# A change to a kernel

A Trainium2 kernel in raw Bass. Each change is traced through the code before it is run; then its result is given, and at the end why.

## The inputs

From the reference program:

~~~python
D_MODEL = 1024
BATCH = 1
SEQ = 512
DEPTH = 2
DEC_BATCH = 1
DEC_SEQ = 32
PAST_LEN = 512
CHUNK = 64
BAND_CHUNKS = 8
WINDOW_A = BAND_CHUNKS * CHUNK
HA = 8
DHA = 64
HB = 4
DHB = 64
HC = 4
DHC = 128
N_MEM = 256
REL_CLIP = 128
D_FF = 2816
QBLOCK = 128
D_MIX = HA * DHA + HB * 2 * DHB
D_IN = 3 * HA * DHA + 3 * HB * 2 * DHB
EPS = 1e-6
NEG_INF = -1e30
kernel_name = 'streaming_hybrid_band_diff_encoder'
_drawn_inputs = setup_inputs
def setup_inputs(seed: int = 0) -> dict:
    key = jax.random.key(seed)
    ks = jax.random.split(key, 21)
    def nrm(k, shape, scale):
        return jax.random.normal(k, shape, jnp.float32) * scale
    wa = min(WINDOW_A, PAST_LEN)
    return {
        'x_prompt': nrm(ks[0], (BATCH, SEQ, D_MODEL), 1.0),
        'x_sample': nrm(ks[1], (DEC_BATCH, DEC_SEQ, D_MODEL), 1.0),
        'mem_prompt': nrm(ks[2], (BATCH, N_MEM, D_MODEL), 1.0),
        'cache_a_k': nrm(ks[3], (DEPTH, DEC_BATCH, wa, HA, DHA), 1.0),
        'cache_a_v': nrm(ks[4], (DEPTH, DEC_BATCH, wa, HA, DHA), 1.0),
        'cache_b_k': nrm(ks[5], (DEPTH, DEC_BATCH, PAST_LEN, HB, 2, DHB), 1.0),
        'cache_b_v': nrm(ks[6], (DEPTH, DEC_BATCH, PAST_LEN, HB, 2 * DHB), 1.0),
        'cache_mem_k': nrm(ks[7], (DEPTH, DEC_BATCH, N_MEM, HC, DHC), 1.0),
        'cache_mem_v': nrm(ks[8], (DEPTH, DEC_BATCH, N_MEM, HC, DHC), 1.0),
        'norm_g': 1.0 + nrm(ks[9], (DEPTH, 8, D_MODEL), 0.05),
        'w_ffn_gu': nrm(ks[10], (DEPTH, 2, D_MODEL, 2 * D_FF), D_MODEL ** -0.5),
        'w_ffn_dn': nrm(ks[11], (DEPTH, 2, D_FF, D_MODEL), D_FF ** -0.5),
        'w_in': nrm(ks[12], (DEPTH, D_MODEL, D_IN), D_MODEL ** -0.5),
        'rel_bias': nrm(ks[13], (DEPTH, HA, 2 * REL_CLIP + 1), 0.1),
        'diff_lambda': nrm(ks[14], (DEPTH, 4, DHB), 0.1),
        'subln_g': 1.0 + nrm(ks[15], (DEPTH, 2 * DHB), 0.05),
        'w_out': nrm(ks[16], (DEPTH, D_MIX, D_MODEL), D_MIX ** -0.5),
        'mem_norm_g': 1.0 + nrm(ks[17], (DEPTH, D_MODEL), 0.05),
        'w_cq': nrm(ks[18], (DEPTH, D_MODEL, HC * DHC), D_MODEL ** -0.5),
        'w_ckv': nrm(ks[19], (DEPTH, D_MODEL, 2 * HC * DHC), D_MODEL ** -0.5),
        'w_co': nrm(ks[20], (DEPTH, HC * DHC, D_MODEL), (HC * DHC) ** -0.5),
    }
def setup_inputs(seed=0):
    import zlib
    import numpy as np
    out = dict(_drawn_inputs(seed))
    spreads = {}
    factors = {'rel_bias': 5.054}
    for name, (base, spread) in spreads.items():
        noise = np.random.default_rng([zlib.crc32(name.encode()), seed]).standard_normal(out[name].shape)
        drawn = base * np.exp(spread * noise) if base else spread * noise
        out[name] = __import__('jax').numpy.asarray(drawn.astype(out[name].dtype))
    for name, factor in factors.items():
        out[name] = (out[name] * factor).astype(out[name].dtype)
    return out
~~~

## The kernel

This version passes the check below. Parts that the changes do not touch are left out, as marked.

~~~python
import math
import numpy as np
import concourse.bass as bass
import concourse.mybir as mybir
F32 = mybir.dt.float32
F32R = mybir.dt.float32r
ACT = mybir.ActivationFunctionType
ALU = mybir.AluOpType
AX = mybir.AxisListType
DEPTH, D, DFF = 2, 1024, 2816
SEQ, SAMPLE, NMEM, PAST = 512, 32, 256, 512
T = SEQ + SAMPLE
H = T // 2
KD = D // 128
# ... lines 15 to 21 left out
GU, DN, IN, OUT, CKV, CQ, CO = 22, 8, 12, 4, 4, 2, 2
AT_IN = GU + DN
# ... lines 24 to 26 left out
AT_CO = AT_CQ + CQ
AT_FFN = [0, AT_CO + CO]
PAIRS = AT_FFN[1] + GU + DN
DNB = KF // 2
# ... lines 31 to 156 left out
def build(nc, x_prompt, x_sample, mem_prompt, cache_a_k, cache_a_v, cache_b_k, cache_b_v,
# ... lines 158 to 161 left out
    at = [(16512 + 31) // 32 * 32]
    def place(name, shape, dtype=F32, offset=None):
        size = int(np.prod(shape[1:])) * 4
        if offset is None:
            offset = at[0]
            at[0] += (size + 31) // 32 * 32
        return nc.alloc_sbuf_tensor_at(name, shape, dtype, offset=offset)
# ... lines 169 to 175 left out
    y_ffn = place("y_ffn", [128, KD, T], offset=u_lo_at)
    w_raw = place("w_raw", [128, 2, DNB * 128])
    w_hi = place("w_hi", [128, 2, DNB * 128], F32R)
    w_lo = place("w_lo", [128, 2, DNB * 128], F32R)
    square = place("square", [128, 2, T])
    sumsq = place("sumsq", [128, T])
    r_pre_at = at[0]
# ... lines 183 to 199 left out
    masktile_at = at[0]
# ... lines 201 to 208 left out
    headinv = place("headinv", [128, 4 * (NT + 1)])
    q_stack = place("q_stack", [128, 4, 2 * SAMPLE])
    dist = place("dist", [128, TABW])
    arena = at[0]
# ... lines 213 to 218 stand in the diff
    qk = place("qk", [128, 16, T])
    v_nat_at = at[0]
    v_nat = place("v_nat", [128, NT + 1, 1024])
    fresh_at = at[0]
    fresh = place("fresh", [128, 2, T])
    kc_t_at = at[0]
    kc_t = place("kc_t", [128, 4, PAST])
    kc_nat_at = at[0]
    kc_nat = place("kc_nat", [128, 2, 512])
    vc_at = at[0]
    vc = place("vc", [128, 4, 512])
    table = place("table", [128, 2, TABW])
    k_nat_at = at[0]
# ... lines 232 to 236 left out
    y_mix = place("y_mix", [128, KD, T], offset=arena)
    qc = place("qc", [128, 4, T], offset=arena + KD * T * 4)
    mem = place("mem", [128, 2, D], offset=arena + (KD + 4) * T * 4)
    m_hi = place("m_hi", [128, KD, NMEM], F32R, offset=v_nat_at)
    m_lo = place("m_lo", [128, KD, NMEM], F32R, offset=v_nat_at + KD * NMEM * 4)
    mk_t = place("mk_t", [128, 4, NMEM], offset=v_nat_at + 2 * KD * NMEM * 4)
    mv_t = place("mv_t", [128, 2, NMEM], offset=fresh_at)
    cmk_t = place("cmk_t", [128, 4, NMEM], offset=kc_t_at)
    mk_nat = place("mk_nat", [128, 2, 512], offset=kc_t_at + 4 * NMEM * 4)
    cmk_nat = place("cmk_nat", [128, 2, 512], offset=kc_nat_at)
    mv_nat = place("mv_nat", [128, 2, 512], offset=vc_at)
    cmv = place("cmv", [128, 2, 512], offset=vc_at + 4096)
    memsquare = place("memsquare", [128, D], offset=k_nat_at)
# ... lines 250 to 255 stand in the diff
    SQ = (sq_gu, sq_in, sq_cq, sq_gu)
    x_nat = place("x_nat", [128, NT + 1, D], offset=arena)
    gains_nat = place("gains_nat", [18, D], offset=arena + 24576)
    sub_nat = place("sub_nat", [DEPTH, 128], offset=arena + 28672)
    lam_in = place("lam_in", [128, DEPTH, 4, 64], offset=arena + 29696)
    lam_prod = place("lam_prod", [128, 64], offset=arena + 32768)
    lam_dot = place("lam_dot", [128, 2 * DEPTH], offset=arena + 33280)
    lam_exp = place("lam_exp", [128, 2 * DEPTH], offset=arena + 33536)
    bias_in = place("bias_in", [16, 257], offset=arena + 34816)
    bias_rev = place("bias_rev", [16, 767], offset=arena + 104448)
    masktile = place("masktile", [64, 64], offset=masktile_at)
    y_nat = place("y_nat", [128, 2, D], offset=arena)
    psum = nc.alloc_psum_tensor("psum", [128, 8, 512], F32)
# ... lines 269 to 273 left out
    w_loaded = [sem(f"w_loaded{s}") for s in range(2)]
    w_hi_ready, w_lo_ready, chunk_done = sem("w_hi_ready"), sem("w_lo_ready"), sem("chunk_done")
# ... lines 276 to 278 left out
    rev_ready, rev_stored, tab_made, tab_masked = sem("rev_ready"), sem("rev_stored"), sem("tab_made"), sem("tab_masked")
# ... lines 280 to 323 left out
    def slot_ap(slot, rows, n, start=0):
# ... lines 325 to 332 left out
    def w_blocks(ring, slot, n=8):
        return ring[:, slot, 0:n * 128]
# ... lines 335 to 353 left out
        slot = h % 4
# ... lines 355 to 367 left out
    def _(sp):
        def load(pair, slot, src, first=False, n=8):
            if not first:
                sp.wait_ge(w_hi_ready, 2 * pair + slot - 1)
                sp.wait_ge(w_lo_ready, 2 * pair + slot - 1)
                settled(sp)
            blocks = w_blocks(w_raw, slot, n).rearrange("p (k n) -> p k n", k=src.shape[1])
            sp.dma_start(blocks, src).then_inc(w_loaded[slot], 16)
# ... lines 376 to 390 left out
        def tiles(base, w, pairs, start=0):
# ... lines 392 to 395 left out
        def load_cache_keys(l, g, k):
            slot = k if g == 0 else k % 2
            if g:
                sp.wait_ge(slot_ready, l * TOTAL["use"] + CACHE_USES[k if k < 2 else 4 + k - 2] + 1)
            sp.dma_start(key_tile(slot), k_cache[g][l][bass.ds(k * 128, 128), :]).then_inc(kc_loaded[slot], 16)
        def load_table(l, h):
            if h >= 4:
                sp.wait_ge(biased, l * TOTAL["biased"] + LAST_BIASED["A", h - 4])
            sp.dma_start(prompt_table(h), tab_dram[l * 8 + h, :, 128:TABW]).then_inc(tab_loaded[h % 4], 16)
        def load_stack_table(l, g):
            if g:
                sp.wait_ge(biased, l * TOTAL["biased"] + STACKS[0]["scores"][0]["biased"] + 1)
            for j in range(STACK):
                sp.dma_start(stack_table[SAMPLE * j:SAMPLE * j + SAMPLE, :], tab_dram[l * 8 + STACK * g + j, 0:SAMPLE, 0:T]
                             ).then_inc(stack_loaded, 16)
        for s in range(2):
            load(0, s, w_gu_v[0][:, :, s * DFF:s * DFF + 128], first=True)
        for l in range(DEPTH):
            base = l * PAIRS
# ... lines 415 to 421 stand in the diff
            sp.dma_start(vc[:, :, :], v_cache[0][l].rearrange("(k p) n -> p k n", p=128)).then_inc(vc_loaded, 16)
            load_table(l, 0)
            load_table(l, 1)
            tiles(base + AT_IN, w_in_v[l], IN, 2)
            pair(base + AT_OUT, w_out_v[l], 0)
            sp.wait_ge(fresh_ready, l * 24 + 24)
            sp.wait_ge(fresh_turned, l * 16 + 16)
            sp.wait_ge(qk_kept, l * 16 + 16)
# ... lines 430 to 442 left out
            sp.wait_ge(values_done, l * TOTAL["unit"] + STACKS[1]["unit"] + 1)
            sp.dma_start(vc[:, :, :], v_cache[1][l].rearrange("(k p) n -> p k n", p=128)).then_inc(vc_loaded, 16)
            sp.wait_ge(values_done, l * TOTAL["unit"] + OWN_COUNT["unit"])
            sp.wait_ge(v_stored, l * 64 + 64)
            sp.dma_start(mem[:, :, :], mem_prompt.rearrange("b (k p) d -> p (b k) d", p=128)).then_inc(mem_loaded, 16)
            sp.dma_start(cmk_nat[:, :, :], fl(cache_mem_k)[l].rearrange("(k p) n -> p k n", p=128)).then_inc(cmk_loaded, 16)
            sp.dma_start(cmv[:, :, :], fl(cache_mem_v)[l].rearrange("(k p) n -> p k n", p=128)).then_inc(cmv_loaded, 16)
# ... lines 450 to 461 left out
    def _(pool):
# ... lines 463 to 480 left out
        pool.dma_start(rev_dram[:, 0:767], bias_rev[:, :]).then_inc(rev_stored, 16)
        pool.wait_ge(rev_stored, 16)
# ... lines 483 to 524 left out
        pool.wait_ge(k_stored, 64 * DEPTH)
        pool.wait_ge(v_stored, 64 * DEPTH)
        pool.wait_ge(mem_stored, 32 * DEPTH)
    @block.tensor
    def _(pe):
# ... lines 530 to 532 left out
        def sweeps(pair, slot, bank, inputs, blocks, first, last, half=None, hook=None):
            n = len(blocks)
            pe.wait_ge(w_hi_ready, 2 * pair + slot + 1)
            for i in range(2 * n):
                if hook and i % 3 == 0:
                    hook(i // 3)
                b, low = divmod(i, 2)
                term(w_hi, slot, b, bank, inputs(blocks[b])[low], first and i == 0, False, half)
            pe.wait_ge(w_lo_ready, 2 * pair + slot + 1)
# ... lines 542 to 547 left out
        def term(weight, slot, b, bank, xs, start, stop, half=None):
# ... lines 549 to 554 left out
        def product(slot, b, bank, xs, start, stop, half=None):
# ... lines 556 to 559 left out
        def token_sums(sums, half, bank, col):
            for i, start in enumerate(GROUPS):
                t = half * H + start
                mm = pe.matmul(psum[:, bank, col + i:col + i + 1], sums[:, t:t + 128], ones[:, 0:1], start=True, stop=True)
# ... lines 564 to 579 left out
            token_sums(sumx, 0, bank, 0)
            token_sums(sumx, 1, bank, 3).then_inc(x_norm, 1)
        def spread_x(q, half, bank):
            pe.wait_ge(x_inverse, q + 1)
# ... lines 584 to 593 stand in the diff
            def sweep(slot, half, weight, part, ks=range(KD), last=False):
                for k in ks:
                    mm = one(slot, half, weight, part, k, last)
# ... lines 597 to 638 stand in the diff
        def h_in(k):
            return h_hi[:, k, :], h_lo[:, k, :]
        def ffn(l, f):
            q = 4 * l + 3 * f
            n = 2 * l + f
            st = 3 * f
            base = l * PAIRS + AT_FFN[f]
            def tile(pair, bank, local):
                for s in range(2):
                    pe.wait_ge((gate_scaled, up_scaled)[s], n * KF + local - 1)
                    sweeps(pair, s, bank + 2 * s, u_in, range(KD), True, True).then_inc(chunk_done, 1)
            late_norms(base, q)
            sweeps(base + 1, 0, 4, u_in, range(KD), True, True).then_inc(chunk_done, 1)
# ... lines 652 to 659 left out
            sweeps(base + 1, 1, 6, u_in, range(KD), True, True, 1).then_inc(chunk_done, 1)
# ... lines 661 to 679 left out
            sweeps(pair, 0, 2, h_in, range(DNB), True, False, 1, early).then_inc(chunk_done, 1)
            sweeps(pair, 1, 2, h_in, range(DNB, KF), False, True, 1).then_inc(chunk_done, 1)
# ... lines 682 to 687 left out
        def down(l, st, n, pair, parity, m):
            if not (isinstance(m, int) and m < 2):
                pe.wait_ge(y_ready, l * Y_AT[4] + Y_AT[st] + m - 1)
            sweeps(pair, 0, 2 * parity, h_in, range(DNB), True, False).then_inc(chunk_done, 1)
            pe.wait_ge(h_lo_ready, (n + 1) * KF)
            sweeps(pair, 1, 2 * parity, h_in, range(DNB, KF), False, True).then_inc(chunk_done, 1)
        def early_out(l):
            pair = l * PAIRS + AT_OUT
            pe.wait_ge(split_lo, l * TOTAL["split"] + 4)
            for m in range(2):
# ... lines 698 to 701 left out
                pe.wait_ge(w_lo_ready, 2 * pair + m + 1)
# ... lines 703 to 708 left out
        def early_cross(l):
            pe.wait_ge(w_lo_ready, 2 * (l * PAIRS + AT_CO) + 1)
# ... lines 711 to 713 left out
        def attention(l, steps):
            for step in steps:
                for it in step["uses"]:
# ... lines 717 to 719 left out
                    if it["use"] == "cache":
# ... lines 721 to 731 left out
                        for m in range(4):
                            mm = turn(bank_ap(bank, 128, 128, m * 128), src[:, m * 128:(m + 1) * 128])
                    elif it["use"] == "out":
# ... lines 735 to 747 left out
                        for i in range(NT if stacked else NT + 1):
                            mm = turn(bank_ap(bank, 128, rows_of(i), i * 128),
                                      o_nat[0:rows_of(i), it["tile"] % 4, i, :])
                        for half in range(2 if stacked else 0):
                            j = 2 * (it["tile"] % 2) + half
                            frames = slice(SAMPLE * j, SAMPLE * j + SAMPLE)
                            mm = pe.matmul(flat[64 * half:64 * half + 64, bank * 512 + SEQ:bank * 512 + T],
                                           o_nat[frames, it["tile"], NT, 64 * half:64 * half + 64], ident[frames, frames],
                                           start=True, stop=True)
                    else:
                        mm = score(l, it, bank)
                    mm.then_inc(slot_ready, 1)
                    if it["use"] == "out" and it["tile"] >= 5:
                        late_out(l, it["tile"] - 1)
                for u in step["turn"]:
# ... lines 763 to 774 left out
                    if u["stacked"] == "new":
                        mm = turn(psum[0:SAMPLE, 4 + ub, 0:rows], p[0:rows, PAST:PAST + SAMPLE])
                    else:
                        if u["stacked"]:
                            n = PAST
                        for k in range((n + 127) // 128):
                            keys = min(128, n - k * 128)
                            mm = turn(psum[0:keys, 4 + ub, k * rows:(k + 1) * rows], p[0:rows, k * 128:k * 128 + keys])
                    mm.then_inc(turned, 1)
                for u in step["value"]:
                    ub, rows, h = u["unit"] % 2, rows_in(u), u["h"]
                    pe.wait_ge(turned_kept, l * TOTAL["turned"] + u["turned"])
                    if u["stacked"] == "new":
                        g = h // STACK
                        mm = pe.matmul(psum[:, 7 - ub, 0:256], turned_home(u)[0:SAMPLE, 0:128],
# ... lines 790 to 795 left out
                    if u["stacked"]:
                        g = h // STACK
                        pe.wait_ge(vc_loaded, l * 32 + 16)
                        for k in range(4):
                            mm = pe.matmul(psum[:, 6 + ub, 0:256], turned_home(u)[:, k * 128:(k + 1) * 128],
# ... lines 801 to 813 left out
                    for k in range(tiles):
# ... lines 815 to 822 left out
                        mm = pe.matmul(psum[0:rows, 6 + ub, 0:128],
# ... lines 824 to 826 left out
        def score(l, it, bank):
# ... lines 828 to 836 left out
            if u["stacked"]:
# ... lines 838 to 843 left out
                for half in range(2):
                    tile = h // 2 + half
                    out = flat[64 * half:64 * half + 64, bank * 512:bank * 512 + T]
                    mm = pe.matmul(out[:, PAST:T], q_stack[:, tile, :], qk[:, 4 + tile, SEQ:T], start=True, stop=True)
# ... lines 848 to 864 left out
        for k in range(KD):
            if k >= 2:
                pe.wait_ge(x_ready, k - 1)
            for i in range(NT + 1):
                mm = turn(slot_ap(k % 2, 128, rows_of(i), i * 128),
                          x_nat[0:rows_of(i), i, k * 128:(k + 1) * 128])
            mm.then_inc(x_turned, 1)
        pe.wait_ge(x_ready, KD)
        pe.wait_ge(setup_vals, 5)
        for l in range(DEPTH):
            base = l * PAIRS
            ffn(l, 0)
            def turn_fresh(g, m):
# ... lines 878 to 882 left out
                for i in range(NT + 1):
                    mm = turn(flat[0:rows_of(i), 2048 + par * 1024 + i * 128:2048 + par * 1024 + i * 128 + 128],
                              fresh[:, par, i * 128:i * 128 + rows_of(i)])
                mm.then_inc(fresh_turned, 1)
# ... lines 887 to 893 left out
            for g in range(2):
                for m in range(12):
# ... lines 896 to 899 left out
                    elif g or m >= 2:
                        sweeps(base + AT_IN + g * 6 + m // 2, m % 2, in_bank(g, m), u_in, range(KD), True, True,
                               hook=norms if (g, m) == (0, 2) else None).then_inc(chunk_done, 1)
# ... lines 903 to 911 left out
            for m in range(KD):
                if m >= 4:
                    pe.wait_ge(y_ready, y_count(l, 1, m - 2))
                if m in (5, 6):
                    pe.wait_ge(mem_normed, l * 2 + 2)
                    for k in range(4 * (m - 5), 4 * (m - 4)):
                        if k >= 4:
                            pe.wait_ge(m_lo_ready, l * 8 + k - 3)
                        for i in range(2):
                            mm = turn(psum[:, 4 + k % 4, i * 128:(i + 1) * 128], mem[:, i, k * 128:(k + 1) * 128])
                        mm.then_inc(mem_turned, 1)
                if m >= 2:
                    pe.wait_ge(w_lo_ready, 2 * (base + AT_OUT) + m + 1)
                for k in range(0 if m >= 2 else KD - 1, KD):
                    product(m % 2, k, OUT_BANK[m], u_in(k), k == 0, k == KD - 1)
                pe_last[0].then_inc(chunk_done, 1)
# ... lines 928 to 933 left out
            for m in range(KD + 1):
                if m < KD:
                    if m >= 2:
                        pe.wait_ge(kv_kept, l * 8 + m - 1)
                    sweeps(base + AT_CKV + m // 2, m % 2, m % 2, lambda k: (m_hi[:, k, :], m_lo[:, k, :]), range(KD),
                           True, True, hook=memory_norms if m == 0 else None).then_inc(chunk_done, 1)
# ... lines 940 to 942 left out
                if m >= 1:
# ... lines 944 to 948 left out
                    for i in range(2):
                        mm = turn(psum[:, 2 + t % 2, i * 128:(i + 1) * 128], src[:, i * 128:(i + 1) * 128])
                    mm.then_inc(kv_turned, 1)
# ... lines 952 to 958 left out
            for m in range(2, 4):
# ... lines 960 to 963 left out
                sweeps(base + AT_CQ + 1, m % 2, CQ_BANK[m], u_in, range(KD), True, True,
                       hook=spreads if m == 2 else None).then_inc(chunk_done, 1)
# ... lines 966 to 968 left out
            def cross_out(m, half=None):
                j, t = divmod(m, 2)
                pe.wait_ge(w_lo_ready, 2 * (base + AT_CO) + j + 1)
                for k in range(0 if m else 3, 4):
                    product(j % 2, 2 * k + t, CO_BANK[m], u_in(k), k == 0, k == 3, half)
                if t and half != 0:
                    pe_last[0].then_inc(chunk_done, 1)
# ... lines 976 to 994 left out
        for i in range(NT + 1):
            pe.wait_ge(x_ready, 32 * DEPTH + (4 if i < 2 else 8))
            if i >= 2:
                pe.wait_ge(y_kept, i - 1)
            for k in range(KD):
                mm = turn(slot_ap(i % 2, rows_of(i), 128, k * 128), x[:, k, i * 128:i * 128 + rows_of(i)])
            mm.then_inc(y_turned, 1)
    @block.scalar
    def _(act):
        def copy(out, src, scale=1.0):
            return act.activation(out, src, ACT.Copy, scale=scale)
        def cut_hi(pair, slot, first=False, n=8):
            act.wait_ge(w_loaded[slot], 16 * (pair + 1))
# ... lines 1008 to 1013 stand in the diff
            if m >= 2:
                before = (m - 2, half) if (m - 2, half) in PIECES[st] else (m - 2, None)
                act.wait_ge(y_summed, s_count(l, st, piece_of(st, *before)))
            if half is None:
                src, sq, dst = banks(bank), two(square[:, m % 2, :]), two(y[:, m, :])
            else:
                src, sq, dst = psum[:, bank + half, 0:H], square[:, m % 2, cols], y[:, m, cols]
            act.activation(sq, src, ACT.Square).then_inc(y_squared, 1)
            act.activation(dst, src, ACT.Copy, scale=gains[:, m, post:post + 1]).then_inc(y_ready, 1)
        def root_of_y(l, st, half):
            act.wait_ge(y_norm, 8 * l + 2 * st + half + 1)
            act.activation(root_y[:, 3 * half:3 * half + 3], psum[:, 4 + half, 0:3], ACT.Sqrt, bias=eps[:, :], scale=1.0 / D
                           ).then_inc(y_root, 1)
        def root_of_x(q, bank):
            act.wait_ge(x_norm, q + 1)
            act.activation(root_x[:, :], psum[:, bank, 0:6], ACT.Sqrt, bias=eps[:, :], scale=1.0 / D).then_inc(x_root, 1)
        def keep_r(q, half, bank):
            act.wait_ge(x_spread, 2 * q + half + 1)
            copy(r_pre[:, half_of(half)], psum[:, bank, 0:H]).then_inc(r_pre_kept, 1)
        def high(q, half, k, gain):
            act.wait_ge(x_ready, 8 * q + (4 * half + k // 2 + 1 if q else k + 1))
            cols = half_of(half)
            act.activation(u_hi[:, k, cols], x[:, k, cols], ACT.Copy, scale=gains[:, k, gain:gain + 1]).then_inc(u_hi_ready, 1)
        def square_x(q, half, p):
            act.wait_ge(x_ready, 8 * q + (4 * half + p + 1 if q else 2 * p + 2))
            cols = half_of(half)
# ... lines 1040 to 1052 stand in the diff
            for p in range(4):
                square_x(q, 0, p)
# ... lines 1055 to 1064 stand in the diff
            base = l * PAIRS + AT_FFN[f]
            def tile(pair, parity, local, n_next=8, first=False):
                if not first:
                    cut_hi(pair + 1, 0, n=n_next)
                act.wait_ge(gate_scaled, n * KF + local + 1)
                act.activation(gate[:, parity, :], gate[:, parity, :], ACT.Silu).then_inc(gate_silu, 1)
                if not first:
                    cut_hi(pair + 1, 1, n=n_next)
                act.wait_ge(hidden, n * KF + local + 1)
                copy(tile_of(h_hi, local), up[:, parity, :]).then_inc(h_hi_ready, 1)
# ... lines 1075 to 1079 left out
            with act.Fori(1, GU // 2 - 1) as j:
                for s in range(2):
                    tile(base + 2 * j + s, s, 2 * j + s)
            tile(base + GU - 2, 0, GU - 2)
            tile(base + GU - 1, 1, GU - 1, n_next=DNB)
            warm(ACT.Sqrt)
            for m in range(DN - 1):
                cut_hi(base + GU + m + 1, 0, n=DNB)
# ... lines 1088 to 1104 stand in the diff
                root_of_y(l, st, 1)
        def attention(l, steps, between=()):
            for t, step in enumerate(steps):
                if t in between:
                    between[t]()
                for u in step["turn"]:
# ... lines 1111 to 1115 left out
                    if u["stacked"] == "new":
                        copy(home[0:SAMPLE, 0:rows], psum[0:SAMPLE, 4 + ub, 0:rows]).then_inc(turned_kept, 1)
# ... lines 1118 to 1121 left out
                    copy(home[:, 0:full], psum[:, 4 + ub, 0:full]).then_inc(turned_kept, 1)
# ... lines 1123 to 1158 left out
        def out_high(l, it):
            tile = it["tile"]
            act.wait_ge(slot_ready, l * TOTAL["use"] + it["use_no"] + 1)
            copy(u_hi[:, tile, :], bank_ap(it["bank"], 128, T), scale=sub_gain[:, :] if tile >= 4 else 1.0).then_inc(split_hi, 1)
        def scale_table(l, h):
            act.wait_ge(biased, l * TOTAL["biased"] + (LAST_BIASED["A", 4 + h] if h < 2 else LAST_BIASED["B", h - 2]))
            copy(table[:, h % 2, :], dist[:, :], scale=-SLOPES[h]).then_inc(tab_scaled, 1)
# ... lines 1166 to 1171 left out
        act.wait_ge(lam_dots, 2 * DEPTH)
# ... lines 1173 to 1175 left out
        for half in range(2):
# ... lines 1177 to 1182 left out
        for l in range(DEPTH):
# ... lines 1184 to 1186 left out
            for g in range(2):
                for m in range(12):
# ... lines 1189 to 1194 left out
                    if m < 8:
                        act.wait_ge(fresh_ready, l * 24 + g * 12 + m + 1)
                        copy(qk[:, g * 8 + m, :], fresh[:, m % 2, :], scale=0.125 if m < 4 else 1.0).then_inc(qk_kept, 1)
# ... lines 1198 to 1203 left out
            for m in range(KD):
# ... lines 1205 to 1212 left out
                if m in (5, 6):
                    for k in range(4 * (m - 5), 4 * (m - 4)):
                        act.wait_ge(mem_turned, l * 8 + k + 1)
                        act.activation(m_hi[:, k, :], psum[:, 4 + k % 4, 0:NMEM], ACT.Copy, scale=gains[:, k, 9:10]).then_inc(m_hi_ready, 1)
                act.wait_ge(chunk_done, 2 * (base + AT_OUT) + m + 1)
# ... lines 1218 to 1221 left out
            def keep_memory(t):
                act.wait_ge(kv_turned, l * 8 + t + 1)
                dst = (mk_nat if t < 4 else mv_nat)[:, :, (t % 4) * 128:(t % 4 + 1) * 128]
                copy(dst, psum[:, 2 + t % 2, 0:NMEM].rearrange("p (i n) -> p i n", i=2)).then_inc(kv_nat, 1)
# ... lines 1226 to 1244 left out
            crossed = base + AT_CO
            def keep_cross(p):
                m, half = CO_PIECES[p]
                if half is None or half == 1:
                    if m % 2:
                        act.wait_ge(chunk_done, 2 * crossed + m // 2 + 1)
                    else:
                        act.wait_ge(cross_tile, l * 8 + (m // 2 + 1 if half is None else 6 + (m - 4) // 2 + 1))
# ... lines 1253 to 1255 left out
            for j in range(2):
                keep_cross(2 * j)
                keep_cross(2 * j + 1)
# ... lines 1259 to 1272 stand in the diff
            act.wait_ge(y_kept, i + 1)
            dst = y_prompt[0, i * 128:(i + 1) * 128, :] if i < NT else y_sample[0]
            act.dma_start(dst, y_nat[0:rows_of(i), i % 2, :]).then_inc(y_stored[i % 2], 16)
# ... lines 1276 to 1278 left out
    def _(dve):
        def stt(out, a, scalar, b, op0, op1):
            return dve.scalar_tensor_tensor(out=out, in0=a, scalar=scalar, in1=b, op0=op0, op1=op1)
        def cut_lo(pair, slot, n=8):
# ... lines 1283 to 1288 stand in the diff
                return
            cols = half_of(half)
            dve.wait_ge(y_squared, y_count(l, st, p))
# ... lines 1292 to 1295 left out
        def recip_y(l, st, half):
            dve.wait_ge(y_root, 8 * l + 2 * st + half + 1)
            dve.reciprocal(inv_y[:, 3 * half:3 * half + 3], root_y[:, 3 * half:3 * half + 3]).then_inc(y_inverse, 1)
        def low(q, half, k, gain):
            cols = half_of(half)
            dve.wait_ge(u_hi_ready, 16 * q + 8 * half + k + 1)
            stt(u_lo[:, k, cols], x[:, k, cols], gains[:, k, gain:gain + 1], u_hi[:, k, cols].bitcast(F32),
                ALU.mult, ALU.subtract).then_inc(u_lo_ready, 1)
        def update_half(l, st, y, half, gain, between=None, later=None):
            q = 4 * l + st + 1
            cols = half_of(half)
            r = psum[:, R_BANK + half, 0:H].rearrange("p (o n) -> p o n", o=1).broadcast_to([128, 2, H])
            dve.wait_ge(y_spread, 8 * l + 2 * st + half + 1)
            for p in range(4):
                part = y[:, 2 * p:2 * p + 2, cols]
                dve.tensor_tensor(part, part, r, ALU.mult).then_inc(y_normed, 1)
                dve.wait_ge(y_normed, 8 * (q - 1) + 4 * half + p + 1)
                into = x[:, 2 * p:2 * p + 2, cols]
# ... lines 1314 to 1325 stand in the diff
            dve.wait_ge(x_squared, 8 * q + 4 * half + 4)
            dve.tensor_tensor(s[:, 0:4, cols], s[:, 0:4, cols], s[:, 4:8, cols], ALU.add).then_inc(x_summed, 1)
        def sum_x(q, half):
# ... lines 1329 to 1333 left out
            dve.wait_ge(x_summed, n + 2)
            dve.tensor_tensor(sumx[:, cols], s[:, 0, cols], s[:, 1, cols], ALU.add).then_inc(x_summed, 1)
        def inverse_x(q):
# ... lines 1337 to 1344 stand in the diff
            cut_lo(pair + 1, 1)
        def ffn(l, f, gain):
            q, n = 4 * l + 3 * f, 2 * l + f
            st = 3 * f
            base = l * PAIRS + AT_FFN[f]
            def tile(pair, parity, local, n_next=8, first=False):
                dve.wait_ge(chunk_done, 2 * pair + 1)
# ... lines 1352 to 1355 left out
                if not first:
                    cut_lo(pair + 1, 0, n_next)
                dve.wait_ge(chunk_done, 2 * pair + 2)
# ... lines 1359 to 1365 left out
                dve.tensor_tensor(tile_of(h_lo, local), up[:, parity, :], tile_of(h_hi, local).bitcast(F32),
                                  ALU.subtract).then_inc(h_lo_ready, 1)
# ... lines 1368 to 1371 left out
            with dve.Fori(1, GU // 2 - 1) as j:
                for s in range(2):
                    tile(base + 2 * j + s, s, 2 * j + s)
            tile(base + GU - 2, 0, GU - 2)
            tile(base + GU - 1, 1, GU - 1, n_next=DNB)
            for m in range(DN - 1):
                cut_lo(base + GU + m + 1, 0, DNB)
                add_y(l, st, m)
# ... lines 1380 to 1397 stand in the diff
        def attention(l, steps, between=()):
            for t, step in enumerate(steps):
                if t in between:
                    between[t]()
# ... lines 1402 to 1417 left out
        def out_low(l, it):
# ... lines 1419 to 1422 left out
            if tile >= 4:
                stt(u_lo[:, tile, :], src, sub_gain[:, :], high, ALU.mult, ALU.subtract).then_inc(split_lo, 1)
            else:
                dve.tensor_tensor(u_lo[:, tile, :], src, high, ALU.subtract).then_inc(split_lo, 1)
# ... lines 1427 to 1450 left out
        def combine(l, u):
            s0, s1 = (it["score"] for it in u["scores"])
            first, second = (probs_at(it) for it in u["scores"])
# ... lines 1454 to 1516 left out
        for n in range(DEPTH):
            stt(neglam_all[:, n:n + 1], lam_exp[:, 2 * n + 1:2 * n + 2], LAM_INIT[n],
                lam_exp[:, 2 * n:2 * n + 1], ALU.subtract, ALU.subtract).then_inc(setup_vals, 1)
        dve.wait_ge(setup_t, 1)
        dve.tensor_copy(gains_all[:, :, :], psum[:, 4, 0:KD * 18].rearrange("p (k n) -> p k n", k=KD)).then_inc(setup_vals, 1)
# ... lines 1522 to 1531 left out
        for half in range(2):
# ... lines 1533 to 1535 left out
        for l in range(DEPTH):
# ... lines 1537 to 1548 left out
            for g in range(2):
                for m in range(12):
# ... lines 1551 to 1554 left out
                    dve.wait_ge(chunk_done, 2 * (base + AT_IN) + w + 1)
# ... lines 1556 to 1581 left out
            for m in range(KD):
                if m in (5, 6):
                    for k in range(4 * (m - 5), 4 * (m - 4)):
                        dve.wait_ge(m_hi_ready, l * 8 + k + 1)
                        stt(m_lo[:, k, :], psum[:, 4 + k % 4, 0:NMEM], gains[:, k, 9:10], m_hi[:, k, :].bitcast(F32),
                            ALU.mult, ALU.subtract).then_inc(m_lo_ready, 1)
# ... lines 1588 to 1595 left out
            def memory_copy(m):
                if m < KD:
                    dve.wait_ge(chunk_done, 2 * (base + AT_CKV) + m + 1)
# ... lines 1599 to 1601 left out
                    dve.tensor_copy(dst, psum[:, m % 2, 0:NMEM]).then_inc(kv_kept, 1)
# ... lines 1603 to 1625 left out
            cut_lo(base + AT_CQ + 1, 1)
            inverse_x(q)
            dve.wait_ge(r_pre_kept, 2 * q + 2)
            for m in range(4):
                dve.wait_ge(chunk_done, 2 * (base + AT_CQ) + m + 1)
                stt(two(qc[:, m, :]), banks(CQ_BANK[m]), 128 ** -0.5, two(r_pre[:, :]), ALU.mult, ALU.mult).then_inc(qc_ready, 1)
            attention(l, CROSS, {7: lambda: cut_lo(base + AT_CQ + 2, 0), 10: lambda: cut_lo(base + AT_CQ + 2, 1)})
            crossed = base + AT_CO
            add_y(l, 2, 1)
            cut_lo(crossed + 1, 0)
            add_y(l, 2, 2)
            add_y(l, 2, 3)
# ... lines 1638 to 1656 stand in the diff
            late_sums(q + 1, crossed + 2)
            ffn(l, 1, 8)
        for i in range(NT + 1):
            dve.wait_ge(y_turned, i + 1)
# ... lines 1661 to 1667 left out
_OUTS = [(1, SEQ, D), (1, SAMPLE, D), (DEPTH, 1, SEQ, 8, 64), (DEPTH, 1, SEQ, 8, 64),
# ... lines 1669 to 1686 left out
~~~

## The check

Each version is built for the chip and then run in the instruction-level simulator with its race detector on. The run must end, and the outputs must be finite and agree with the reference within bounds. A version can fail by a data race, a semaphore race, a deadlock, NaN or inf, wrong values, a read of memory that it has not written, or a refusal by the build. The simulator fills memory that was never written with NaN and refuses most reads of bytes that still belong to an earlier tile.

## Change 1, to the kernel above

~~~diff
--- before.py
+++ after.py
@@ -213,6 +213,7 @@
     h_hi = place("h_hi", [128, KF, T], F32R)
     h_lo_at = at[0]
     h_lo = place("h_lo", [128, KF, T], F32R)
+    gate_at = at[0]
     gate = place("gate", [128, 2, T])
     up = place("up", [128, 2, T])
     at[0] = arena
@@ -250,6 +251,9 @@
     headsquare = place("headsquare", [128, 128], offset=fresh_at)
     kc_more = place("kc_more", [128, 2, 512], offset=o_nat_at + 2 * (NT + 1) * 128 * 4)
     stack_table = place("stack_table", [128, T], offset=r_pre_at)
+    first_hi = [place(f"first_hi{i}", [128, 1024], F32R, offset=gate_at + 8192 * i) for i in range(2)]
+    first_lo = [place("first_lo0", [128, 1024], F32R, offset=gate_at + 4096),
+                place("first_lo1", [128, 1024], F32R, offset=r_pre_at)]
     sq_gu = place("sq_gu", [128, KD, T], offset=h_lo_at + 14 * T * 4)
     sq_in = place("sq_in", [128, KD, T], offset=arena + 8 * T * 4)
     sq_cq = place("sq_cq", [128, KD, T], offset=k_nat_at)
@@ -415,7 +419,7 @@
             ffn(l, 0)
             pair(base + AT_IN, w_in_v[l], 0)
             pair(base + AT_IN, w_in_v[l], 1)
-            sp.wait_ge(chunk_done, (l * PAIRS + AT_IN) * 2)
+            sp.wait_ge(chunk_done, (l * PAIRS + AT_IN) * 2 + 2)
             sp.wait_ge(tab_masked, 16)
             for k in range(4):
                 load_cache_keys(l, 0, k)
@@ -584,10 +588,14 @@
             spread(inv_x, 3 * half, bank).then_inc(x_spread, 1)
         def first_chunks(pair, q, norm_late=None, spread_late=None, second=2):
             fresh = {(slot, half) for slot in range(2) for half in range(2)}
+            def weights(slot, low, k):
+                if norm_late:
+                    return (first_hi, first_lo)[low][slot][:, k * 128:(k + 1) * 128]
+                return (w_hi, w_lo)[low][:, slot, k * 128:(k + 1) * 128]
             def one(slot, half, weight, part, k, last=False):
                 u = (u_hi, u_lo)[part]
                 pe.wait_ge((u_hi_ready, u_lo_ready)[part], 16 * q + 8 * half + k + 1)
-                mm = pe.matmul(psum[:, (0, second)[slot] + half, 0:H], weight[:, slot, k * 128:(k + 1) * 128],
+                mm = pe.matmul(psum[:, (0, second)[slot] + half, 0:H], weights(slot, weight, k),
                                u[:, k, half * H:half * H + H], start=(slot, half) in fresh, stop=last and k == KD - 1)
                 fresh.discard((slot, half))
                 return mm
@@ -597,42 +605,39 @@
                 return mm
             pe.wait_ge(w_hi_ready, 2 * pair + 1)
             if norm_late:
-                sweep(0, 0, w_hi, 0, range(4))
+                sweep(0, 0, 0, 0, range(4))
                 pe.wait_ge(w_lo_ready, 2 * pair + 1)
-                sweep(0, 0, w_lo, 0, range(4))
+                sweep(0, 0, 1, 0, range(4))
                 norm_late()
-                sweep(0, 0, w_hi, 0, range(4, 6))
-                sweep(0, 0, w_lo, 0, range(4, 6))
+                sweep(0, 0, 0, 0, range(4, KD))
+                spread_late()
+                sweep(0, 0, 1, 0, range(4, KD))
                 pe.wait_ge(w_hi_ready, 2 * pair + 2)
-                sweep(1, 0, w_hi, 0, range(6))
-                sweep(0, 0, w_hi, 0, range(6, KD))
-                sweep(0, 0, w_lo, 0, range(6, KD))
-                sweep(1, 0, w_hi, 0, range(6, KD))
-                spread_late()
+                sweep(1, 0, 0, 0)
                 pe.wait_ge(w_lo_ready, 2 * pair + 2)
-                sweep(1, 0, w_lo, 0)
-                sweep(0, 0, w_hi, 1, last=True)
-                sweep(1, 0, w_hi, 1, last=True)
+                sweep(1, 0, 1, 0)
+                sweep(0, 0, 0, 1, last=True)
+                sweep(1, 0, 0, 1, last=True)
                 for k in range(KD):
                     for slot in range(2):
-                        one(slot, 1, w_hi, 0, k)
-                        one(slot, 1, w_lo, 0, k)
+                        one(slot, 1, 0, 0, k)
+                        one(slot, 1, 1, 0, k)
                 for slot in range(2):
-                    sweep(slot, 1, w_hi, 1, last=True).then_inc(chunk_done, 1)
+                    sweep(slot, 1, 0, 1, last=True).then_inc(chunk_done, 1)
             else:
-                sweep(0, 0, w_hi, 0)
+                sweep(0, 0, 0, 0)
                 pe.wait_ge(w_lo_ready, 2 * pair + 1)
-                sweep(0, 0, w_lo, 0)
+                sweep(0, 0, 1, 0)
                 pe.wait_ge(w_hi_ready, 2 * pair + 2)
-                sweep(1, 0, w_hi, 0)
+                sweep(1, 0, 0, 0)
                 pe.wait_ge(w_lo_ready, 2 * pair + 2)
-                sweep(1, 0, w_lo, 0)
+                sweep(1, 0, 1, 0)
                 for slot in range(2):
-                    sweep(slot, 1, w_hi, 0)
-                    sweep(slot, 1, w_lo, 0)
+                    sweep(slot, 1, 0, 0)
+                    sweep(slot, 1, 1, 0)
                 for slot in range(2):
                     for half in range(2):
-                        mm = sweep(slot, half, w_hi, 1, last=True)
+                        mm = sweep(slot, half, 0, 1, last=True)
                     mm.then_inc(chunk_done, 1)
         def u_in(k):
             return u_hi[:, k, :], u_lo[:, k, :]
@@ -1008,6 +1013,14 @@
             if not first:
                 act.wait_ge(chunk_done, 2 * pair + slot - 1)
             copy(w_blocks(w_hi, slot, n), w_blocks(w_raw, slot, n)).then_inc(w_hi_ready, 1)
+        def cut_first_hi(pair, slot):
+            act.wait_ge(w_loaded[slot], 16 * (pair + 1))
+            act.wait_ge(rev_stored, 16)
+            copy(first_hi[slot][:, :], w_blocks(w_raw, slot, 8)).then_inc(w_hi_ready, 1)
+        def cut_second_hi(pair, slot):
+            act.wait_ge(w_loaded[slot], 16 * (pair + 1))
+            act.wait_ge(chunk_done, 2 * (pair - 2) + slot + 1)
+            copy(w_blocks(w_hi, slot, 8), w_blocks(w_raw, slot, 8)).then_inc(w_hi_ready, 1)
         def keep_y(y, l, st, p, post, bank):
             m, half = PIECES[st][p]
             cols = half_of(half)
@@ -1040,13 +1053,12 @@
             act.activation(SQ[q % 4][:, 2 * p:2 * p + 2, cols], x[:, 2 * p:2 * p + 2, cols], ACT.Square).then_inc(x_squared, 1)
         def warm(function):
             act.activation(warmed[:, :], eps[:, :], function).then_inc(warm_done, 1)
-        def early_half(q, gain, keep_late, root_late, cut_second):
-            for k in range(4):
+        def early_half(q, gain, ahead, keep_late, root_late):
+            for k in range(ahead):
                 high(q, 0, k, gain)
             keep_late()
-            for k in range(4, 6):
+            for k in range(ahead, 6):
                 high(q, 0, k, gain)
-            cut_second()
             root_late()
             for k in range(6, KD):
                 high(q, 0, k, gain)
@@ -1055,10 +1067,10 @@
         def late_half(q, gain, pair):
             for k in range(KD):
                 high(q, 1, k, gain)
+            cut_second_hi(pair + 1, 0)
+            cut_second_hi(pair + 1, 1)
             for p in range(4):
                 square_x(q, 1, p)
-            cut_hi(pair + 1, 0)
-            cut_hi(pair + 1, 1)
         def ffn(l, f, post, gain):
             q, n = 4 * l + 3 * f, 2 * l + f
             st = 3 * f
@@ -1088,17 +1100,20 @@
                 act.wait_ge(chunk_done, 2 * (base + GU + m) + 2)
                 keep_y(y_ffn, l, st, m, post, 2 * (m % 2))
                 cut_hi(base + GU + m + 1, 1, n=DNB)
+            after = base + GU + DN
+            more = l + 1 < DEPTH or f == 0
+            if more:
+                cut_first_hi(after, 0)
             act.wait_ge(half_done, n + 1)
             keep_y(y_ffn, l, st, 7, post, 2)
+            if more:
+                cut_first_hi(after, 1)
             root_of_y(l, st, 0)
-            after = base + GU + DN
-            more = l + 1 < DEPTH or f == 0
             def keep_late():
                 act.wait_ge(chunk_done, 2 * after)
                 keep_y(y_ffn, l, st, 8, post, 2)
             if more:
-                cut_hi(after, 0)
-                early_half(q + 1, gain, keep_late, lambda: root_of_y(l, st, 1), lambda: cut_hi(after, 1))
+                early_half(q + 1, gain, 6, keep_late, lambda: root_of_y(l, st, 1))
                 late_half(q + 1, gain, after)
             else:
                 keep_late()
@@ -1259,14 +1274,16 @@
                 cut_hi(crossed + 1, j)
             for p in range(4, 8):
                 keep_cross(p)
+                if p == 5:
+                    cut_first_hi(crossed + 2, 0)
+            cut_first_hi(crossed + 2, 1)
             root_of_y(l, 2, 0)
             keep_cross(8)
             keep_cross(9)
-            cut_hi(crossed + 2, 0)
             def keep_late():
                 keep_cross(10)
                 keep_cross(11)
-            early_half(q + 1, 6, keep_late, lambda: root_of_y(l, 2, 1), lambda: cut_hi(crossed + 2, 1))
+            early_half(q + 1, 6, 4, keep_late, lambda: root_of_y(l, 2, 1))
             late_half(q + 1, 6, crossed + 2)
             ffn(l, 1, 7, 8)
         for i in range(NT + 1):
@@ -1283,6 +1300,10 @@
             dve.wait_ge(w_hi_ready, 2 * pair + slot + 1)
             dve.tensor_tensor(w_blocks(w_lo, slot, n), w_blocks(w_raw, slot, n),
                               w_blocks(w_hi, slot, n).bitcast(F32), ALU.subtract).then_inc(w_lo_ready, 1)
+        def cut_first_lo(pair, slot):
+            dve.wait_ge(w_hi_ready, 2 * pair + slot + 1)
+            dve.tensor_tensor(first_lo[slot][:, :], w_blocks(w_raw, slot, 8), first_hi[slot][:, :].bitcast(F32),
+                              ALU.subtract).then_inc(w_lo_ready, 1)
         def add_y(l, st, p):
             m, half = PIECES[st][p]
             if m == 0:
@@ -1314,12 +1335,13 @@
                 dve.tensor_tensor(into, part, into, ALU.add).then_inc(x_ready, 1)
                 if between:
                     between(p)
-            if later:
-                later()
             if gain is not None:
                 dve.wait_ge(x_ready, 8 * q + 4 * half + 4)
-                for k in range(KD):
+            for k in range(KD):
+                if gain is not None:
                     low(q, half, k, gain)
+                if later:
+                    later(k)
         def fold_x(q, half):
             cols = half_of(half)
             s = SQ[q % 4]
@@ -1337,8 +1359,10 @@
             dve.wait_ge(x_root, q + 1)
             dve.reciprocal(inv_x[:, :], root_x[:, :]).then_inc(x_inverse, 1)
         def late_sums(q, pair):
+            cut_lo(pair + 1, 0)
             fold_x(q, 0)
-            cut_lo(pair + 1, 0)
+            if q:
+                dve.wait_ge(chunk_done, 2 * pair + 2)
             sum_x(q, 0)
             fold_x(q, 1)
             sum_x(q, 1)
@@ -1380,18 +1404,18 @@
                 cut_lo(base + GU + m + 1, 1, DNB)
             after = base + GU + DN
             more = l + 1 < DEPTH or f == 0
+            if more:
+                cut_first_lo(after, 0)
             add_y(l, st, 7)
             recip_y(l, st, 0)
-            def between(p):
-                if p == 1 and more:
-                    cut_lo(after, 0)
-                if p == 2:
+            if more:
+                cut_first_lo(after, 1)
+            def later(k):
+                if k == 2:
                     add_y(l, st, 8)
-            def later():
-                if more:
-                    cut_lo(after, 1)
-                recip_y(l, st, 1)
-            update_half(l, st, y_ffn, 0, gain if more else None, between, later)
+                if k == 4:
+                    recip_y(l, st, 1)
+            update_half(l, st, y_ffn, 0, gain if more else None, later=later)
             update_half(l, st, y_ffn, 1, gain if more else None)
             if more:
                 late_sums(q + 1, after)
@@ -1638,19 +1662,20 @@
             cut_lo(crossed + 1, 1)
             for p in range(4, 8):
                 add_y(l, 2, p)
+                if p == 5:
+                    cut_first_lo(crossed + 2, 0)
             recip_y(l, 2, 0)
+            cut_first_lo(crossed + 2, 1)
             def between(p):
                 if p == 0:
                     add_y(l, 2, 8)
                     add_y(l, 2, 9)
-                if p == 1:
-                    cut_lo(crossed + 2, 0)
                 if p == 2:
                     add_y(l, 2, 10)
                     add_y(l, 2, 11)
-            def later():
-                cut_lo(crossed + 2, 1)
-                recip_y(l, 2, 1)
+            def later(k):
+                if k == 2:
+                    recip_y(l, 2, 1)
             update_half(l, 2, y_mix, 0, 6, between, later)
             update_half(l, 2, y_mix, 1, 6)
             dve.wait_ge(mem_stored, l * 32 + 32)
~~~

### Trace

1. The diff, hunk by hunk.
- Layout: `gate_at`, and `first_hi`/`first_lo`, four [128,1024] F32R tiles at `gate_at`, `gate_at+4096`, `gate_at+8192` and `r_pre_at`.
- SP: the wait before cache loads becomes `chunk_done` 2·pair+2.
- PE `first_chunks`: weights come from `first_*` when `norm_late` is given; sweeps are reordered, `spread_late` comes sooner.
- ACT: `cut_first_hi`, `cut_second_hi`, `early_half(ahead)`, `late_half` cutting before squaring, and calls in `ffn` and the cross part.
- DVE: `cut_first_lo`, `later(k)` inside the low loop, `late_sums` with a `chunk_done` wait, and calls in `ffn` and the cross part.

2. Addresses. T=544, KF=22. `h_hi` starts at `arena` and takes 47872 bytes, `h_lo` the same, so `gate_at` = arena+95744. `gate` ends at +100096 and `up` at +104448. `first_hi0` is 95744..99840, `first_lo0` 99840..103936, `first_hi1` 103936..108032. `sq_gu` starts at 47872+30464=78336 and takes 17408, so it ends exactly at 95744. `sq_in` is 17408..34816. Neither meets the new tiles. `first_hi1` passes the end of `bias_rev` (104448+3068=107516) by 516 bytes. The full space total cannot be formed because lines 232 to 236 are left out.

3. Can `first_hi1` destroy `bias_rev` before it goes to DRAM? `cut_first_hi` has `act.wait_ge(rev_stored, 16)`, the completion of that store, the one printed increment. Closed.

4. `first_hi0` over `gate`, `first_lo0` over `gate`/`up`. ACT has waited on `chunk_done` 2·(base+GU+m)+2 for m up to 6, and PE waited `h_lo_ready` (n+1)·KF before those second down chunks. All DVE reads of `up` are therefore over. DVE writes `first_lo0` after `w_hi_ready`, which follows ACT's own last reads. Closed.

5. `first_lo1` is 4096 bytes at `r_pre_at`; `r_pre` is one T row, 2176 bytes. What takes the other 1920? The lines are left out. The only added wait near such a tile is in `late_sums`, before `sum_x`, which writes `sumx`; this fits `sumx` lying there. The old `sumx` is read by PE before `x_norm`, ACT's root and DVE's `x_root` wait, so the overwrite is ordered. The new `sumx` is written after `chunk_done` 2·pair+2, when PE has used both slots. `keep_r` writes `r_pre` after `x_spread`, a matmul that needs this `sumx`. TensorE matmuls complete in program order, as the Trainium skill's TensorE page states. Closed as far as printed.

6. Next FFN writes into the tiles. `gate[0]` (+0..2176) lies within `first_hi0`, and DVE waits `chunk_done` 2·pair+1, set after the last slot 0 matmul. `up[0]` (+4352..6528) lies in `first_lo0`, slot 0 as well. `up[1]` (+6528..8704) meets `first_hi1`, but DVE passed 2·pair+2 in `late_sums`. Closed.

7. Attention buffers over the tiles after IN. Keys, `vc` and tables follow SP's wait for 2·pair+2. Does this hold back weights that PE needs? Pairs AT_IN and AT_IN+1 are loaded before it; the first two chunks use only AT_IN. No cycle. `fresh` is 55296..59648, clear of the tiles.

8. Slots in `w_hi`/`w_lo`. Pair `after` no longer uses them, so the previous user is `after-1`. With pair=after+1, `cut_second_hi` waits 2·(after-1)+slot+1: slot 0 gives the first down chunk of m=7, slot 1 the second. The half 0 sweeps precede those increments. `cut_lo` relies on `w_hi_ready`, which carries the same wait. The increments stay in order: after.0, after.1, after+1.0, after+1.1. SP's reload of `w_raw` for after+1 slot 0 waits for 2·after+1 on both, which `cut_first_*` supply. Pair after+2 uses `cut_hi` with 2·pair+slot-1, correct again.

9. Pair 0 at q=0 has no `norm_late`, so it uses `w_hi`. A call of `late_half` with pair 0 would ask for `chunk_done` -1 and 0, which protects no live weights. Is it called? ACT lines 1177 to 1182 are left out and follow their own `for half in range(2)`. No printed line shows such a call. DVE's `if q:` covers its own case; `cut_lo(1, 0)` before `fold_x` needs only PE's chunk 1, whose lows come before.

10. Deadlock in the FFN tail. ACT: cut slot 0, `half_done`, keep 7, cut slot 1, root 0, high 0..5, keep 8, root 1, high 6 and 7. DVE: lo 0, add 7, recip 0, lo 1, update p=0..3, low 0..2, add 8, low 3 and 4, recip 1, low 5..7. PE: hi 0..3, lo 0..3, `norm_late`, hi 4..7, `spread_late`. High 5 needs x_ready p=2, before add 8. Add 8 needs keep 8, which needs `chunk_done` 2·after. `norm_late` needs add 8; root 1 follows; recip 1 needs low 4, which high 4 has preceded; hi 6 and 7 follow root 1. It resolves.

11. The cross tail. With `ahead`=4, high 3 needs x_ready p=1. DVE's add 10 and 11 at p=2 wait for `keep_late`, which follows high 3: no cycle. Had it been 6, high 4 would need p=2, whose `x_ready` comes before `between(2)`, so even that would not decide it. `recip_y` at k=2 waits on root 1, which follows `norm_late` and high 5; high 5 needs p=2 only. DVE's `cut_first_lo` after add 5 waits for ACT's cut after keep 5, and ACT does not wait on a later add. Resolves.

12. `y_ffn` shares `u_lo`. Low for half 0 writes half 0 columns while keep 8 writes row 7, half 1 columns. Disjoint. `square_x` into `sq_in` overlaps `h_hi`, but still comes after `keep_late` waited on 2·after. PE half 1 low reads follow `u_lo_ready` 16q+8+k+1.

13. PSUM. With `second`=2, slot 1 half 0 writes bank 2 after ACT's keep 7, since `u_hi_ready` follows it in ACT's queue and the keep uses that same queue, strictly FIFO. Bank 3 is written after high of half 1, later than keep 8. `start` flags still go first once per (slot, half), each in its own bank. Every product appears once: hi·hi, lo·hi and hi·lo over k=0..7.

14. `first_*` for crossed+2 are cut after keep 5, when the output product already needs every attention tile; turned tiles in that region are dead. Operands are F32R in SBUF like `w_hi`. `later` now takes k, and both printed definitions do; any other caller is left out.

15. No fault follows from the printed lines. The riskiest new access is `first_lo1` over `r_pre` and its neighbour, closed by `dve.wait_ge(chunk_done, 2 * pair + 2)`. What remains is the unseen neighbour layout and the q=0 start. The forecast is a pass.

Verdict before the run: it passes the check (chance of passing: 82 in 100).

### Result

The version passed the check. It also gave the right result on a Trainium2 chip.

## Why change 1 passed

A near version failed with a data race:

~~~text
RaceCondition: Single-core race (core 0)
WRITE(first_hi1_120) without proper synchronization with prior op READ(bias_rev_134) that updates rev_stored to 16, but this WRITE only waited on rev_stored >= 0. The prior op is SDMA packets on SWDGE queue 0 (qPoolDynamic) engines 0,1,2,3,4,5,6,7,8,9,10,11,12,13,14,15 (#5 on engine 0).
Prior Instruction I-854 :  PL DMACopy wait:S[rev_ready]>=2 out=[dt.float32@bias_rev_dram_set:[[768, 16], [1, 767]]] in=[dt.float32@bias_rev_134_set:[[767, 16], [1, 767]]] queue=qPoolDynamic mode=Copy oob_is_err=True cce_op=AluOpType.bypass single_packet=False ant_dge_precooked=False  update:S[rev_stored]+=16
[cut]
~~~

From that version to this one:

~~~diff
--- before.py
+++ after.py
@@ -1016,4 +1016,5 @@
         def cut_first_hi(pair, slot):
             act.wait_ge(w_loaded[slot], 16 * (pair + 1))
+            act.wait_ge(rev_stored, 16)
             copy(first_hi[slot][:, :], w_blocks(w_raw, slot, 8)).then_inc(w_hi_ready, 1)
         def cut_second_hi(pair, slot):
~~~

The easiest place to break is the first `cut_first_hi(after, 1)`. `first_hi1` sits at `gate_at + 8192`, which is `arena` + 103936 to 108032. `bias_rev` occupies `arena` + 104448 to 107516. Before the change, `gate` and `up` ended exactly at 104448, so those FFN tiles never touched it. The pool queue reads `bias_rev` by `pool.dma_start(rev_dram[:, 0:767], bias_rev[:, :])`, whose completion raises `rev_stored` by 16. ACT now writes the same bytes.

The line that keeps it right is `act.wait_ge(rev_stored, 16)` in `cut_first_hi`. It is the only line that differs from the near version. There the message reports WRITE(`first_hi1_120`) against READ(`bias_rev_134`) by I-854, with `rev_stored >= 0` as all that was waited for. The FFN work on PE, ACT and DVE that comes before carries no wait on that store. Elapsed time is not an order.

The deciding rule is in the message, and the Trainium skill's DMA page agrees: only the full 16 means that the data has landed.

Two other reuses close by printed waits: `gate` and `up` by `chunk_done` and `h_lo_ready`, `w_hi` by `2 * (pair - 2) + slot + 1`. The tail past `r_pre`, and the reuse of attention tiles before `crossed + 2`, rest on unprinted placement. Both the simulator and the chip run gave right results.

The trace in hindsight. The forecast was right. Step 3 decided it: it found the overlap of `first_hi1` with `bias_rev` from step 2's addresses (107516 against 108032, 516 bytes beyond) and closed it with the wait that the near version lacks. Step 15 ranked `first_lo1` as the riskiest access, while the near version shows the failure at `first_hi1`. Step 5 rested on left-out lines and a guess that `sumx` follows `r_pre`. Step 9 rested on the unprinted start for q=0, and step 14 on attention tiles whose placement is not fully printed. The result settles these doubts for the simulator, and the space total as well; it does not show where the tiles lie.

To carry over. When a new tile is laid over dead scratch, compare its end with every setup tile placed there. If a DMA on another queue reads one of them, look for a wait on that DMA's full completion count before the first write.
